# Decode-stream conv gate projection computed in token rows and transposed back, with two next-layer modulation loads issued earlier

A Trainium2 kernel in raw Bass, reviewed for correctness before it was run.

## The reference

~~~python
import math
import jax
import jax.numpy as jnp
from jax import lax
import numpy as np
D_MODEL = 1024
BATCH = 1
SEQ = 512
DEPTH = 2
DEC_BATCH = 1
DEC_SEQ = 64
PAST_LEN = 256
CHUNK = 64
N_HEADS = 4
HEAD_DIM = 64
V_DIM = 2 * HEAD_DIM
ATTN_WIDTH = N_HEADS * V_DIM
QK_COLS = N_HEADS * 2 * HEAD_DIM
ROT_DIM = HEAD_DIM // 4
ROPE_THETA = 500000.0
CONV_CH = D_MODEL - ATTN_WIDTH
CONV_WIDTH = 31
CONV_STATE = CONV_WIDTH - 1
MIX_WIDTH = ATTN_WIDTH + CONV_CH
IN_COLS = 2 * QK_COLS + ATTN_WIDTH + 2 * CONV_CH
N_EXPERTS = 16
N_GROUPS = 4
EXPERTS_PER_GROUP = N_EXPERTS // N_GROUPS
TOP_K = 2
D_EXPERT = D_MODEL // 2
DEEPNORM_ALPHA = (2 * DEPTH) ** 0.25
DEEPNORM_BETA = (8 * DEPTH) ** -0.25
Q_BLOCK = 128
LN_EPS = 1e-5
kernel_name = 'hymba_diffattn_conformer_conv_grouped_moe_stream'
def _layer_norm(x, g, b, eps=LN_EPS):
    xf = x.astype(jnp.float32)
    mu = jnp.mean(xf, -1, keepdims=True)
    var = jnp.mean(jnp.square(xf - mu), -1, keepdims=True)
    y = (xf - mu) * lax.rsqrt(var + eps) * g.astype(jnp.float32) + b.astype(jnp.float32)
    return y.astype(x.dtype)
def _rms_norm(x, g, eps=LN_EPS):
    xf = x.astype(jnp.float32)
    y = xf * lax.rsqrt(jnp.mean(xf * xf, -1, keepdims=True) + eps) * g.astype(jnp.float32)
    return y.astype(x.dtype)
def _partial_rope(x, pos):
    half = ROT_DIM // 2
    inv_freq = jnp.power(ROPE_THETA, -jnp.arange(half, dtype=jnp.float32) * 2.0 / ROT_DIM)
    ang = pos.astype(jnp.float32)[:, None] * inv_freq[None, :]
    cos = jnp.cos(ang)[None, :, None, None, :]
    sin = jnp.sin(ang)[None, :, None, None, :]
    xr = x[..., :ROT_DIM].astype(jnp.float32)
    x1, x2 = xr[..., :half], xr[..., half:]
    rot = jnp.concatenate([x1 * cos - x2 * sin, x2 * cos + x1 * sin], -1).astype(x.dtype)
    return jnp.concatenate([rot, x[..., ROT_DIM:]], -1)
def _diff_attend(q, k, v, lam, mask):
    s = jnp.einsum('bqhmd,bkhmd->bhmqk', q, k).astype(jnp.float32) * (HEAD_DIM ** -0.5)
    if mask is not None:
        s = jnp.where(mask, s, -jnp.inf)
    p = jax.nn.softmax(s, axis=-1)
    a = p[:, :, 0] - lam * p[:, :, 1]
    return jnp.einsum('bhqk,bkhe->bqhe', a.astype(v.dtype), v)
def _prompt_attention(q, k, v, lam):
    B, S = q.shape[0], q.shape[1]
    nb = S // Q_BLOCK
    qb = q.reshape(B, nb, Q_BLOCK, N_HEADS, 2, HEAD_DIM).transpose(1, 0, 2, 3, 4, 5)
    k_chunk = jnp.arange(S) // CHUNK
    def one_block(args):
        q_blk, i = args
        q_chunk = (i * Q_BLOCK + jnp.arange(Q_BLOCK)) // CHUNK
        mask = k_chunk[None, :] <= q_chunk[:, None]
        return _diff_attend(q_blk, k, v, lam, mask)
    out = lax.map(one_block, (qb, jnp.arange(nb)))
    return out.transpose(1, 0, 2, 3, 4).reshape(B, S, N_HEADS, V_DIM)
def _causal_depthwise_conv(u_pad, w, b):
    out = lax.conv_general_dilated(u_pad, w[:, None, :], window_strides=(1,), padding='VALID',
                                   dimension_numbers=('NWC', 'WIO', 'NWC'),
                                   feature_group_count=CONV_CH)
    return out + b
def _moe(h, w_router, b_router, w_gate, w_up, w_down):
    scores = jax.nn.softmax((h @ w_router).astype(jnp.float32), axis=-1)
    sel = scores + b_router.astype(jnp.float32)
    grp = sel.reshape(sel.shape[:-1] + (N_GROUPS, EXPERTS_PER_GROUP))
    group_score = lax.top_k(grp, TOP_K)[0].sum(-1)
    best_group = jnp.argmax(group_score, axis=-1)
    expert_group = jnp.arange(N_EXPERTS) // EXPERTS_PER_GROUP
    masked = jnp.where(expert_group == best_group[..., None], sel, -jnp.inf)
    _, idx = lax.top_k(masked, TOP_K)
    w_sel = jnp.take_along_axis(scores, idx, axis=-1)
    w_sel = w_sel / jnp.sum(w_sel, -1, keepdims=True)
    combine = jnp.sum(jax.nn.one_hot(idx, N_EXPERTS, dtype=jnp.float32) * w_sel[..., None], -2)
    hg = jnp.einsum('btd,edf->btef', h, w_gate)
    hu = jnp.einsum('btd,edf->btef', h, w_up)
    act = jax.nn.silu(hg) * hu * combine.astype(h.dtype)[..., None]
    return jnp.einsum('btef,efd->btd', act, w_down)
def _trunk_layer(x, c, pos, l, past_k, past_v, past_conv,
                 w_ada, b_ada, w_in, lambda_qk, subln_g, conv_w, conv_b, conv_ln_g, conv_ln_b,
                 w_out, ln1_g, ln1_b, ln2_g, ln2_b, w_router, b_router, w_gate, w_up, w_down):
    B, T = x.shape[0], x.shape[1]
    mod = jax.nn.silu(c) @ w_ada + b_ada
    sh_a, sc_a, g_a, sh_f, sc_f, g_f = jnp.split(mod[:, None, :], 6, axis=-1)
    h = x * (1.0 + sc_a) + sh_a
    proj = h @ w_in
    q, k, v, u = jnp.split(proj, [QK_COLS, 2 * QK_COLS, 2 * QK_COLS + ATTN_WIDTH], axis=-1)
    q = _partial_rope(q.reshape(B, T, N_HEADS, 2, HEAD_DIM), pos)
    k = _partial_rope(k.reshape(B, T, N_HEADS, 2, HEAD_DIM), pos)
    v = v.reshape(B, T, N_HEADS, V_DIM)
    lam_init = 0.8 - 0.6 * math.exp(-0.3 * l)
    lq = lambda_qk.astype(jnp.float32)
    lam = jnp.exp(jnp.sum(lq[0] * lq[1])) - jnp.exp(jnp.sum(lq[2] * lq[3])) + lam_init
    if past_k is None:
        o = _prompt_attention(q, k, v, lam)
        u_hist = jnp.zeros((B, CONV_STATE, CONV_CH), x.dtype)
    else:
        k_all = jnp.concatenate([past_k.astype(k.dtype), k], axis=1)
        v_all = jnp.concatenate([past_v.astype(v.dtype), v], axis=1)
        o = _diff_attend(q, k_all, v_all, lam, None)
        u_hist = past_conv
    o = (_rms_norm(o, subln_g) * (1.0 - lam_init)).reshape(B, T, ATTN_WIDTH)
    u_a, u_g = jnp.split(u, 2, axis=-1)
    glu = u_a * jax.nn.sigmoid(u_g)
    glu_pad = jnp.concatenate([u_hist.astype(glu.dtype), glu], axis=1)
    new_conv = glu_pad[:, -CONV_STATE:]
    cv = _causal_depthwise_conv(glu_pad, conv_w, conv_b)
    cv = jax.nn.silu(_layer_norm(cv, conv_ln_g, conv_ln_b))
    mix = jnp.concatenate([o, cv], axis=-1) @ w_out
    x = _layer_norm(DEEPNORM_ALPHA * x + g_a * mix, ln1_g, ln1_b)
    h = x * (1.0 + sc_f) + sh_f
    ffn = _moe(h, w_router, b_router, w_gate, w_up, w_down)
    x = _layer_norm(DEEPNORM_ALPHA * x + g_f * ffn, ln2_g, ln2_b)
    return x, k, v, new_conv
def setup_inputs(seed: int = 0) -> dict:
    key = jax.random.key(seed)
    ks = jax.random.split(key, 26)
    D = D_MODEL
    def nrm(k, shape, scale=1.0):
        return jax.random.normal(k, shape, jnp.float32) * scale
    return {
        'x_prompt': nrm(ks[0], (BATCH, SEQ, D)),
        'x_sample': nrm(ks[1], (DEC_BATCH, DEC_SEQ, D)),
        'cache_k': nrm(ks[2], (DEPTH, DEC_BATCH, PAST_LEN, N_HEADS, 2, HEAD_DIM)),
        'cache_v': nrm(ks[3], (DEPTH, DEC_BATCH, PAST_LEN, N_HEADS, V_DIM)),
        'state_conv': nrm(ks[4], (DEPTH, DEC_BATCH, CONV_STATE, CONV_CH), 0.5),
        'c_prompt': nrm(ks[5], (BATCH, D)),
        'c_sample': nrm(ks[6], (DEC_BATCH, D)),
        'w_ada': nrm(ks[7], (DEPTH, D, 6 * D), 0.5 * D ** -0.5),
        'b_ada': nrm(ks[8], (DEPTH, 6 * D), 0.02),
        'w_in': nrm(ks[9], (DEPTH, D, IN_COLS), D ** -0.5),
        'lambda_qk': nrm(ks[10], (DEPTH, 4, HEAD_DIM), 0.1),
        'subln_g': 1.0 + nrm(ks[11], (DEPTH, V_DIM), 0.02),
        'conv_w': nrm(ks[12], (DEPTH, CONV_WIDTH, CONV_CH), CONV_WIDTH ** -0.5),
        'conv_b': nrm(ks[13], (DEPTH, CONV_CH), 0.02),
        'conv_ln_g': 1.0 + nrm(ks[14], (DEPTH, CONV_CH), 0.02),
        'conv_ln_b': nrm(ks[15], (DEPTH, CONV_CH), 0.02),
        'w_out': nrm(ks[16], (DEPTH, MIX_WIDTH, D), DEEPNORM_BETA * MIX_WIDTH ** -0.5),
        'ln1_g': 1.0 + nrm(ks[17], (DEPTH, D), 0.02),
        'ln1_b': nrm(ks[18], (DEPTH, D), 0.02),
        'ln2_g': 1.0 + nrm(ks[19], (DEPTH, D), 0.02),
        'ln2_b': nrm(ks[20], (DEPTH, D), 0.02),
        'w_router': nrm(ks[21], (D, N_EXPERTS), D ** -0.5),
        'b_router': nrm(ks[22], (N_EXPERTS,), 0.01),
        'w_gate': nrm(ks[23], (DEPTH, N_EXPERTS, D, D_EXPERT), D ** -0.5),
        'w_up': nrm(ks[24], (DEPTH, N_EXPERTS, D, D_EXPERT), D ** -0.5),
        'w_down': nrm(ks[25], (DEPTH, N_EXPERTS, D_EXPERT, D), DEEPNORM_BETA * D_EXPERT ** -0.5),
    }
def reference(x_prompt, x_sample, cache_k, cache_v, state_conv, c_prompt, c_sample,
              w_ada, b_ada, w_in, lambda_qk, subln_g, conv_w, conv_b, conv_ln_g, conv_ln_b,
              w_out, ln1_g, ln1_b, ln2_g, ln2_b, w_router, b_router, w_gate, w_up, w_down):
    pos_p = jnp.arange(x_prompt.shape[1], dtype=jnp.int32)
    pos_s = PAST_LEN + jnp.arange(x_sample.shape[1], dtype=jnp.int32)
    xp, xs = x_prompt, x_sample
    k_p, v_p, cv_p, k_s, v_s, cv_s = [], [], [], [], [], []
    for l in range(DEPTH):
        lw = (w_ada[l], b_ada[l], w_in[l], lambda_qk[l], subln_g[l], conv_w[l], conv_b[l],
              conv_ln_g[l], conv_ln_b[l], w_out[l], ln1_g[l], ln1_b[l], ln2_g[l], ln2_b[l],
              w_router, b_router, w_gate[l], w_up[l], w_down[l])
        xp, kn, vn, cn = _trunk_layer(xp, c_prompt, pos_p, l, None, None, None, *lw)
        k_p.append(kn)
        v_p.append(vn)
        cv_p.append(cn)
        xs, kn, vn, cn = _trunk_layer(xs, c_sample, pos_s, l, cache_k[l], cache_v[l], state_conv[l], *lw)
        k_s.append(kn)
        v_s.append(vn)
        cv_s.append(cn)
    return (xp, xs, jnp.stack(k_p), jnp.stack(v_p), jnp.stack(cv_p),
            jnp.stack(k_s), jnp.stack(v_s), jnp.stack(cv_s))
_drawn_inputs = setup_inputs
def setup_inputs(seed=0):
    import zlib
    import numpy as np
    out = dict(_drawn_inputs(seed))
    spreads = {}
    factors = {'lambda_qk': 5.628,
     'subln_g': 31.154,
     'conv_b': 7.762,
     'conv_ln_g': 32.095,
     'conv_ln_b': 30.224}
    for name, (base, spread) in spreads.items():
        noise = np.random.default_rng([zlib.crc32(name.encode()), seed]).standard_normal(out[name].shape)
        drawn = base * np.exp(spread * noise) if base else spread * noise
        out[name] = jnp.asarray(drawn.astype(out[name].dtype))
    for name, factor in factors.items():
        out[name] = (out[name] * factor).astype(out[name].dtype)
    return out
~~~

## The kernel before

This version passed the check below.

Parts that the change does not touch are left out, as marked.

~~~python
import math
from contextlib import ExitStack
import concourse.bass as bass
import numpy as np
from concourse import mybir
ALU = mybir.AluOpType
ACT = mybir.ActivationFunctionType
F32 = mybir.dt.float32
I32 = mybir.dt.int32
AX_X = mybir.AxisListType.X
P = 128
D = 1024
DEPTH = 2
SEQ = 512
DEC = 64
PAST = 256
HEADS = 4
HD = 64
CONV = 512
TAPS = 31
STATE = TAPS - 1
EXPERTS = 16
GROUPS = 4
PER_GROUP = EXPERTS // GROUPS
TOP = 2
FE = 512
EPS = 1e-5
ALPHA = (2 * DEPTH) ** 0.25
SCALE = HD ** -0.5
NEG = -1e30
KD = D // P
NTOK = SEQ + DEC
TILES = 5
ROWS = [P, P, P, P, DEC]
COL = [0, 128, 256, 384, 512]
GAP = SEQ + STATE
MCOL = [0, 128, 256, 384, GAP]
ORDER = [0, 1, 2, 4, 3]
MW = 640
CW = GAP + DEC
HALF = CW // 2
GW = SEQ + DEC + 2 * STATE
KEYS_S = PAST + DEC
ADA_CHUNKS = 6 * D // 512
CHUNK_W = KD * 512
SLOTS = 6
ALL_SLOTS = SLOTS + 3
ADA_SLOTS = [[2, 3, 6, 8] * 3,
             [0, 1, 3, 4, 6, 3, 8, 2, 6, 3, 8, 2]]
ADA_BANK = [6, 4, 5]
XT_BANK = [0, 2, 4, 0, 2]
BUF_A, BUF_B, BUF_C = (0, 1, 2), (3, 4, 5), (6, 7, 8)
STREAMED = EXPERTS - 2
FIXED = 2
PARTS = 3
BLOCKS = [kind for g in range(2 * PARTS) for kind in (("s", 2 * g), ("s", 2 * g + 1), ("r", g))] + [("s", 12), ("s", 13)]
N_BLOCKS = len(BLOCKS)
T_COUNT, T_START, T_STREAM, T_RESIDENT, T_TILES, T_BASE = 0, 20, 40, 54, 56, 57
TM = 64
TILE = 32
Q = D // 4
MAX_TILES = 62
MIN_TILES = STREAMED + 4 * PARTS
ROOM = 96
LANDED = 16
def lam_init(layer):
    return 0.8 - 0.6 * math.exp(-0.3 * layer)
def build(nc, a):
    with ExitStack() as ctx:
        def sb(name, shape, dt=F32):
            return ctx.enter_context(nc.sbuf_tensor(name, shape, dt))
        def sem(name):
            return ctx.enter_context(nc.semaphore(name))
        mod_dram = nc.dram_tensor("mod_scratch", (2, 6 * D), F32, kind="Internal").ap()
        h_dram = nc.dram_tensor("h_scratch", (NTOK, D), F32, kind="Internal").ap()
        y_dram = nc.dram_tensor("y_scratch", (ROOM * TILE, D), F32, kind="Internal").ap()
        ring = sb("ring", [P, SLOTS * CHUNK_W])
        x = sb("x", [P, TILES, D])
        reg_m = sb("reg_m", [P, KD * MW])
        wide_q, wide_h, wide_v = HEADS * (NTOK + SEQ), KD * NTOK, HEADS * KEYS_S + TILES * 512 + 2 * 512
        reg_w = sb("reg_w", [P, wide_q + wide_h + wide_v])
        reg_q = reg_w[:, 0:wide_q]
        reg_h = reg_w[:, wide_q:wide_q + wide_h]
        reg_v = reg_w[:, wide_q + wide_h:]
        def slot(s):
            if s < SLOTS:
                return ring[:, s * CHUNK_W:(s + 1) * CHUNK_W]
            return (reg_q, reg_h, reg_v)[s - SLOTS][:, 0:CHUNK_W]
        def by_k(s):
            return slot(s).rearrange("p (k c) -> p k c", k=KD)
        def by_f(s):
            return slot(s).rearrange("p (k c) -> p k c", k=FE // P)
        def gate_up(buffer):
            first = buffer[0]
            both, apart = (ring[:, first * CHUNK_W:], CHUNK_W) if first < SLOTS else (reg_w, wide_q)
            return both[:, 0:2 * apart].rearrange("p (s c) -> p s c", s=2)
        o = 4 * CHUNK_W
        glu = ring[:, o:o + 4 * GW].rearrange("p (j c) -> p j c", j=4)
        o += 4 * GW
        qk_row = ring[:, o:o + 1024].rearrange("p (b c) -> p b c", b=2)
        square = ring[:, o:o + 512]
        o += 1024
        prob = ring[:, o:o + 2048].rearrange("p (b m c) -> p b m c", b=2, m=2)
        cache_k_row = ring[:, o:o + 1024].rearrange("p (b c) -> p b c", b=2)
        sig = ring[:, o + 1024:o + 1024 + 2 * NTOK].rearrange("p (b c) -> p b c", b=2)
        new_conv = ring[:, o + 1024:o + 2048].rearrange("p (b c) -> p b c", b=2)
        conv_at = o + 1024 + 2 * NTOK
        o += 2048
        attn = ring[:, o:o + 1024].rearrange("p (b c) -> p b c", b=2)
        o += 1024
        attn_t = ring[:, o:o + 1024].rearrange("p (b c) -> p b c", b=2)
        o += 1024
        out_row = ring[:, o:o + 512]
        odd_sum = ring[:, conv_at:conv_at + CW]
        assert conv_at + CW <= SLOTS * CHUNK_W
        assert o + 512 <= SLOTS * CHUNK_W
        h_t = reg_h[:, :].rearrange("p (k t) -> p k t", k=KD)
        gate_bc = reg_h[:, 0:2 * D].rearrange("p (s c) -> p s c", s=2)
        ln_g_bc = reg_h[:, 2 * D:3 * D]
        ln_b_bc = reg_h[:, 3 * D:4 * D]
        gate2_bc = slot(2)[:, 0:2 * D].rearrange("p (s c) -> p s c", s=2)
        ln2_g_bc = slot(2)[:, 2 * D:3 * D]
        ln2_b_bc = slot(2)[:, 3 * D:4 * D]
        route_t = [reg_h[:, 4096:4608].rearrange("p (k t) -> p k t", k=4),
                   reg_v[:, 4096:4608].rearrange("p (k t) -> p k t", k=4)]
        mix_t = reg_m[:, :].rearrange("p (k t) -> p k t", k=KD)
        mod_row = reg_m[:, 0:1536].rearrange("p (r c) -> p r c", r=3)
        zeros = reg_m[:, 4096:4096 + D]
        landing = [reg_m[:, at:at + Q] for at in (1536, 1536 + Q, 4352, 4352 + Q)]
        landing_of = {"s0": (0,), "s1": (1,), "r": (2, 3)}
        tok_t = [reg_m[:, 2048 + b * Q:2048 + (b + 1) * Q].rearrange("p (k t) -> p k t", k=KD) for b in range(2)]
        silu_g = [reg_m[:, 2560 + b * P:2560 + (b + 1) * P] for b in range(2)]
        act_row = [reg_m[:, 2816 + b * P:2816 + (b + 1) * P] for b in range(2)]
# ... lines 134 to 162 left out
        part_slots = reg_m[:, o + 1022:o + 1028].rearrange("p (r q) -> p r q", r=2)
        assert o + 1028 <= KD * MW
        tile_hot = reg_m[:, o - 896 + 224:o - 896 + 224 + TOP * TILES * MAX_TILES].rearrange("p (n a) -> p n a", n=TOP * TILES)
        assert TOP * TILES * MAX_TILES <= 672
# ... lines 167 to 226 left out
        pair = [ctx.enter_context(nc.psum_tensor(f"pair{i}", [P, 2, 512], F32)) for i in range(4)]
# ... lines 228 to 293 left out
        std_done = sem("std_done")
        h_ready = sem("h_ready")
        h_out = [sem("h_out0"), sem("h_out1")]
        route_t_mm = sem("route_t_mm")
        route_t_done = sem("route_t_done")
        logit_mm = sem("logit_mm")
        logit_max = sem("logit_max")
        logit_exp = sem("logit_exp")
        mask_ready = sem("mask_ready")
        prefix_ready = sem("prefix_ready")
        rank_mm = sem("rank_mm")
        table_ready = sem("table_ready")
        slots_ready = sem("slots_ready")
        hot_ready = sem("hot_ready")
        slot_mm = sem("slot_mm")
        index_ready = sem("index_ready")
        index_now = sem("index_now")
        gathered = {c: sem(f"gathered_{c}") for c in landing_of}
        turned = {c: sem(f"turned_{c}") for c in landing_of}
        tok_done = sem("tok_done")
        up_mm = sem("up_mm")
        silu_done = sem("silu_done")
        act_done = sem("act_done")
        act_t_done = sem("act_t_done")
        y_mm = sem("y_mm")
        y_done = sem("y_done")
        y_out = sem("y_out")
        picked_in = [sem(f"picked_in{b}") for b in range(4)]
        picked_read = sem("picked_read")
        gated2 = sem("gated2")
        pick_scaled = sem("pick_scaled")
        var2_done = sem("var2_done")
        std2_done = sem("std2_done")
        x_done = sem("x_done")
        final_out = sem("final_out")
        dve_step = sem("dve_step")
        pool_step = sem("pool_step")
        y_zeroed = sem("y_zeroed")
        pe_held = sem("pe_held")
        pool_held = sem("pool_held")
        n_setup = 5
        xt_per, pr_per, rope_per, qt_per, at_per = 2 * TILES, 3 * TILES, 2 * TILES, 2 * TILES + 2, TILES * HEADS
        block = ctx.enter_context(nc.Block())
        def picks_landed(eng, l, t):
            eng.wait_ge(picked_in[t % 4], TOP * LANDED * ((1 if t % 4 else 2) * l + t // 4 + 1))
        def block_of_table(eng, k):
            return (eng.value_load(table[0:1, T_COUNT + k:T_COUNT + k + 1], min_val=1, max_val=NTOK // TILE if BLOCKS[k][0] == 's' else NTOK // (2 * TILE)),
                    eng.value_load(table[0:1, T_START + k:T_START + k + 1], min_val=0, max_val=MAX_TILES - 1))
        def kind_of(k):
# ... lines 343 to 354 left out
        def _(sp):
# ... lines 356 to 360 left out
            def load(s, dst, src, longest=65536):
# ... lines 362 to 366 left out
                in_flight.append((s, LANDED * fills[s]))
            def load_ada(l, n):
                w_ada = a["w_ada"][l].rearrange("(k p) c -> p k c", p=P)
                load(ADA_SLOTS[l][n], by_k(ADA_SLOTS[l][n]), w_ada[:, :, n * 512:(n + 1) * 512])
            def load_in(l, s, c):
                w_in = a["w_in"][l].rearrange("(k p) c -> p k c", p=P)
# ... lines 373 to 377 left out
            for l in range(DEPTH):
                if l == 0:
# ... lines 380 to 388 left out
                    sp.dma_start(x[:, 0:4, :], a["x_prompt"][0].rearrange("(t p) d -> p t d", p=P)).then_inc(x_in, LANDED)
                    sp.dma_start(x[0:DEC, 4, :], a["x_sample"][0]).then_inc(x_in, LANDED)
                    sp.dma_start(eps[:, :], a["eps"]).then_inc(setup_in, LANDED)
                    sp.dma_start(plan[:, :], a["plan"].rearrange("a c -> (a c)").partition_broadcast(P)).then_inc(setup_in, LANDED)
# ... lines 393 to 415 left out
                w_out = a["w_out"][l].rearrange("(k p) c -> p k c", p=P)
                load(1, by_k(1), w_out[:, :, 0:512])
                sp.wait_ge(proj_mm, pr_per * l + TILES)
                load(2, by_k(2), w_out[:, :, 512:1024])
                def up_rows(name, e):
                    return a[name][l].rearrange("e (p k) c -> p e k c", p=P)[:, e, :, :]
                def load_k(s, src):
                    load(s, by_k(s).unsqueeze(1), src, 4096)
                def load_f(s, e):
                    load(s, by_f(s).unsqueeze(1), up_rows("w_down", e), 4096)
# ... lines 426 to 429 left out
                sp.wait_ge(proj_mm, pr_per * l + 2 * TILES)
                load_k(3, up_rows("w_gate", slice(0, 1)))
                sp.wait_ge(out_t_mm, TILES * (l + 1))
                sp.wait_ge(out_t_done, TILES * (l + 1))
                sp.wait_ge(conv_t_done, 4 * (l + 1))
                load_k(4, up_rows("w_up", slice(0, 1)))
                load_f(5, slice(0, 1))
                sp.wait_ge(h_ready, TILES * (l + 1))
                load_k(6, up_rows("w_gate", slice(1, 2)))
                load_k(7, up_rows("w_up", slice(1, 2)))
                sp.wait_ge(h_out[0], 3 * LANDED * (l + 1))
                sp.wait_ge(h_out[1], 2 * LANDED * (l + 1))
                sp.wait_ge(route_t_mm, 2 * TILES * (l + 1))
                load_f(8, slice(1, 2))
                sp.wait_ge(table_ready, l + 1)
                base = sp.value_load(table[0:1, T_BASE:T_BASE + 1], min_val=0, max_val=DEPTH * MAX_TILES)
                def block_passed(kind, n):
                    at = T_START + BLOCKS.index((kind, n)) + 1
                    sp.wait_ge(y_mm, base + sp.value_load(table[0:1, at:at + 1], min_val=1, max_val=MAX_TILES - 1) + 1)
                for r in range(2):
                    res = sp.value_load(table[0:1, T_RESIDENT + r:T_RESIDENT + r + 1], min_val=0, max_val=EXPERTS - 1)
                    if r == 0:
                        sp.wait_ge(mixout_mm, TILES * (l + 1))
                    else:
                        block_passed("r", PARTS - 1)
                    load_expert(BUF_A, bass.ds(res, 1))
                    for n in range(2 if r == 0 else 8, 8 if r == 0 else STREAMED):
                        e = sp.value_load(table[0:1, T_STREAM + n:T_STREAM + n + 1], min_val=0, max_val=EXPERTS - 1)
                        block_passed("s", n - 2)
                        load_expert((BUF_B, BUF_C)[n % 2], bass.ds(e, 1))
                        if n == 3 and l + 1 < DEPTH:
                            load_b_ada(l + 1)
                            load_small(sp, l + 1)
                block_passed("r", 2 * PARTS - 1)
                for s in range(2):
                    sp.dma_start(gate2_bc[:, s, :], mod_dram[s, 5 * D:6 * D].partition_broadcast(P)).then_inc(bc2_in, LANDED)
                sp.dma_start(ln2_g_bc, a["ln2_g"][l].partition_broadcast(P)).then_inc(bc2_in, LANDED)
                sp.dma_start(ln2_b_bc, a["ln2_b"][l].partition_broadcast(P)).then_inc(bc2_in, LANDED)
                if l + 1 < DEPTH:
                    block_passed("s", STREAMED - 2)
                    for t in range(2):
                        picks_landed(sp, l, t)
                    load_ada(l + 1, 0)
                    load_ada(l + 1, 1)
                    load_ada(l + 1, 2)
                    load_ada(l + 1, 3)
                    for t in range(2, 4):
                        picks_landed(sp, l, t)
                    sp.wait_ge(ada_mm, 3 * (l + 1) + 1)
                    load_in(l + 1, 0, 3)
                    load_in(l + 1, 1, 4)
                    load_ada(l + 1, 4)
                    load_ada(l + 1, 5)
            for t in range(TILES):
                sp.wait_ge(x_done, TILES * (DEPTH - 1) + t + 1)
                dst = a["y_sample"][0] if t == 4 else a["y_prompt"][0, t * P:(t + 1) * P, :]
                sp.dma_start(dst, x[0:ROWS[t], t, :]).then_inc(final_out, LANDED)
            sp.wait_ge(final_out, TILES * LANDED)
        @block.gpsimd
        def _(pool):
            steps = [0]
            def seq(ins):
                steps[0] += 1
                ins.then_inc(pool_step, 1)
                pool.wait_ge(pool_step, steps[0])
            seq(pool.memset(ident[:, :], 0.0))
            seq(pool.affine_select(out=ident[:, :], in_=ident[:, :], compare_op=ALU.not_equal, fill=1.0,
                                   base=0, pattern=[[-1, P]], channel_multiplier=1))
            seq(pool.memset(ones[:, :], 1.0))
# ... lines 499 to 510 left out
            for l in range(DEPTH):
                if l == 0:
                    pool.wait_ge(glu_done, 1)
                    pool.dma_start(y_dram[MIN_TILES * TILE:MAX_TILES * TILE, :].rearrange("(n p) d -> p n d", p=P),
                                   zeros.unsqueeze(1).to_broadcast([P, (MAX_TILES - MIN_TILES) * TILE // P, D])).then_inc(y_zeroed, LANDED)
# ... lines 516 to 525 left out
                pool.wait_ge(new_conv_ready, 2 * (l + 1))
                pool.dma_start(a["conv_prompt"][l, 0], new_conv[0:STATE, 0, :]).then_inc(new_conv_out, LANDED)
                pool.dma_start(a["conv_sample"][l, 0], new_conv[0:STATE, 1, :]).then_inc(new_conv_out, LANDED)
                for t in range(TILES):
                    i = TILES + t
# ... lines 531 to 597 left out
                pool.wait_ge(s, n * LANDED)
        @block.scalar
        def _(act):
            A = nc.scalar.activation
            act.sem_inc(y_done, 1)
            act.sem_inc(y_out, LANDED)
            act.wait_ge(c_in, 2 * LANDED)
            A(c_silu[:, :], c_row[:, :], ACT.Silu).then_inc(c_silu_ready, 1)
            def lambda_exp(l):
                act.wait_ge(lam_ready, 2 * l + 1)
                A(lam_e[:, 2:4], lam_e[:, 0:2], ACT.Exp).then_inc(lam_exp, 1)
            lambda_exp(0)
            for l in range(DEPTH):
                act.wait_ge(cols_ready, l + 1)
                for t in range(TILES):
                    r, s = ROWS[t], t // 4
                    act.wait_ge(xt_mm, xt_per * l + 2 * t + 2)
                    for k in range(4):
                        ins = A(h_t[:, 4 + k, COL[t]:COL[t] + r], bank(XT_BANK[t] + 1)[:, k * P:k * P + r], ACT.Identity,
                                bias=cols[:, 16 * s + 4 + k:16 * s + 5 + k], scale=cols[:, 16 * s + 12 + k:16 * s + 13 + k])
                    ins.then_inc(ht_act, 1)
                for j in range(4):
                    act.wait_ge(u_mm, 4 * l + j + 1)
                    if j >= 2:
                        act.wait_ge(glu_done, 4 * l + j - 1)
                    A(sig[:, j % 2, 0:SEQ], bank(2 * (j % 2) + 1), ACT.Sigmoid)
                    A(sig[:, j % 2, SEQ:NTOK], bank(6 + j % 2)[:, DEC:2 * DEC], ACT.Sigmoid).then_inc(sig_done, 1)
                def leave_t(i):
                    act.wait_ge(qk_t_mm, qt_per * l + i + 1)
                    kind, t = i // TILES, i % TILES
                    r = ROWS[t] if kind < 2 else P
                    if kind == 0:
                        dst = q_t[:, :, COL[t]:COL[t] + r]
                    elif kind == 1 and t < 4:
                        dst = k_t[:, :, t * P:t * P + r]
                    elif kind == 1:
                        dst = ks_t[:, :, PAST:KEYS_S]
                    else:
                        dst = ks_t[:, :, t * P:t * P + P]
                    src = bank(4 + i % 2).rearrange("p (h t) -> p h t", h=HEADS)[:, :, 0:r]
                    A(dst, src, ACT.Copy).then_inc(qk_t_done, 1)
                def leave_rows(out, src, t):
                    if t < 4:
                        return A(out, src, ACT.Copy)
                    for hf in range(2):
                        ins = A(out[:, hf * 2 * P:(hf + 1) * 2 * P], src[hf * DEC:(hf + 1) * DEC, 0:2 * P], ACT.Copy)
                    return ins
                if l:
                    act.wait_ge(picked_read, TILES * l)
                for i in range(3 * TILES):
# ... lines 648 to 660 left out
                    if i == 2:
                        for b in range(2):
                            act.wait_ge(new_conv_mm, 2 * l + b + 1)
                            A(new_conv[0:STATE, b, :], bank(6 + b)[0:STATE, :], ACT.Copy).then_inc(new_conv_ready, 1)
                    if i == TILES + 1:
                        for j in range(4):
                            act.wait_ge(centred, 4 * l + j + 1)
                            A(glu[:, j, 0:CW], mix_t[:, 4 + j, 0:CW], ACT.Square).then_inc(squared, 1)
                    if i == TILES + 3:
                        act.wait_ge(conv_stat_mm, 2 * l + 2)
                        A(glu[:, 0, 0:CW].rearrange("p (b c) -> p b c", b=2), pair[3][:, :, 0:HALF], ACT.Sqrt,
                          bias=eps[:, :]).then_inc(conv_std, 1)
                    if i == 2 * TILES + 2:
# ... lines 674 to 725 left out
                for t in range(TILES + 2):
# ... lines 727 to 730 left out
                    if t >= 2:
                        u = t - 2
                        r = ROWS[ORDER[u]]
                        for hf in range(2):
                            act.wait_ge(route_t_mm, 2 * (TILES * l + u) + hf + 1)
                            if u >= 1:
                                act.wait_ge(logit_mm, TILES * l + u)
                            A(route_t[hf][:, :, 0:r],
                              bank(4 + hf).rearrange("p (k t) -> p k t", k=4)[:, :, 0:r], ACT.Copy).then_inc(route_t_done, 1)
                act.wait_ge(logit_max, l + 1)
                A(score[:, :, :], logits[:, :, :], ACT.Exp).then_inc(logit_exp, 1)
# ... lines 742 to 786 left out
        def _(dve):
            V = nc.vector
# ... lines 789 to 810 left out
            def statistics(out, src, r):
                for hf in range(2):
                    seq(V.bn_stats(stats[0:r, hf, :], src[:, hf * 512:hf * 512 + 512]))
                return V.bn_aggr(out, stats[0:r, :, :])
            def add_bias(l, n):
# ... lines 816 to 823 left out
            def prepare_columns(l):
# ... lines 825 to 831 left out
                by_stream = cols[:, 0:32].rearrange("p (s k) -> p s k", s=2)
                seq(V.tensor_scalar(by_stream[:, :, 8:16], by_stream[:, :, 8:16], 1.0, None, ALU.add))
                seq(V.tensor_scalar(cols[:, 44:45], cols[:, 44:45], 1.0 - lam_init(l), None, ALU.mult))
                seq(V.memset(glu[:, :, 0:STATE], 0.0))
                V.tensor_copy(glu[:, :, STATE + SEQ:STATE + SEQ + STATE],
                              cols[:, 192:312].rearrange("p (j t) -> p j t", j=4)).then_inc(cols_ready, 1)
            prepare_lambda(0)
            prepare_columns(0)
            for l in range(DEPTH):
                for t in range(TILES):
                    r, s = ROWS[t], t // 4
                    dve.wait_ge(xt_mm, xt_per * l + 2 * t + 1)
                    if t == 0:
                        dve.wait_ge(cols_ready, l + 1)
                    for k in range(4):
                        ins = V.tensor_scalar(h_t[:, k, COL[t]:COL[t] + r], bank(XT_BANK[t])[:, k * P:k * P + r],
                                              cols[:, 16 * s + 8 + k:16 * s + 9 + k], cols[:, 16 * s + k:16 * s + k + 1],
                                              ALU.mult, ALU.add)
                    ins.then_inc(ht_dve, 1)
                def gate(j):
                    dve.wait_ge(sig_done, 4 * l + j + 1)
                    V.tensor_tensor(glu[:, j, STATE:STATE + SEQ], bank(2 * (j % 2)), sig[:, j % 2, 0:SEQ], ALU.mult)
                    V.tensor_tensor(glu[:, j, GW - DEC:GW], bank(6 + j % 2)[:, 0:DEC], sig[:, j % 2, SEQ:NTOK],
                                    ALU.mult).then_inc(glu_done, 1)
                def rotate(i):
                    t, r = i % TILES, ROWS[i % TILES]
                    dve.wait_ge(proj_act, pr_per * l + i + 1)
                    src = qk_row[0:r, i % 2, :].rearrange("p (g c) -> p g c", g=8)
                    cos = rope[0:r, t, 0:16].unsqueeze(1).to_broadcast([r, 8, 16])
                    sin = rope[0:r, t, 16:32].unsqueeze(1).to_broadcast([r, 8, 16])
                    V.tensor_tensor(rope_t[0:r, 0, :, :], src[:, :, 0:16], cos, ALU.mult)
                    V.tensor_tensor(rope_t[0:r, 1, :, 0:8], src[:, :, 8:16], sin[:, :, 0:8], ALU.mult)
                    seq(V.tensor_tensor(rope_t[0:r, 1, :, 8:16], src[:, :, 0:8], sin[:, :, 8:16], ALU.mult))
                    V.tensor_tensor(src[:, :, 0:16],
                                    rope_t[0:r, 0, :, :], rope_t[0:r, 1, :, :], ALU.add).then_inc(proj_rope, 1)
                    dve.wait_ge(proj_rope, rope_per * l + i + 1)
                for j in range(4):
                    if j < 3:
                        gate(j)
                    dve.wait_ge(glu_done, 4 * l + j + 1)
                    acc = mix_t[:, 4 + j, 0:CW]
                    tap = cols[:, 64 + TAPS * j:64 + TAPS * (j + 1)]
                    if j == 2 and l == 0:
                        dve.wait_ge(y_zeroed, LANDED)
                    V.tensor_scalar(acc, glu[:, j, 0:CW], tap[:, 0:1], cols[:, 32 + j:33 + j], ALU.mult, ALU.add).then_inc(conv_step, 1)
                    if l or j:
                        dve.wait_ge(conv_done, 4 * l + j)
                    V.tensor_scalar(odd_sum, glu[:, j, 1:1 + CW], tap[:, 1:2], None, ALU.mult).then_inc(conv_step, 1)
                    for w in range(2, TAPS):
                        dve.wait_ge(conv_step, TAPS * (4 * l + j) + w - 1)
                        out = odd_sum if w % 2 else acc
                        V.scalar_tensor_tensor(out=out, in0=glu[:, j, w:w + CW], scalar=tap[:, w:w + 1], in1=out,
                                               op0=ALU.mult, op1=ALU.add).then_inc(conv_step, 1)
                        if j == 2 and w == 22:
                            gate(3)
                        if j == 3 and w % 8 == 4:
                            rotate(w // 8)
                    dve.wait_ge(conv_step, TAPS * (4 * l + j + 1))
# ... lines 890 to 892 left out
                for i in range(4, 2 * TILES):
# ... lines 894 to 899 left out
                    if i == TILES + 4:
                        dve.wait_ge(conv_std, l + 1)
                        seq(V.reciprocal(glu[:, 1, 0:CW], glu[:, 0, 0:CW]))
                        for j in range(4):
                            V.tensor_tensor(mix_t[:, 4 + j, 0:CW], mix_t[:, 4 + j, 0:CW], glu[:, 1, 0:CW], ALU.mult).then_inc(conv_normed, 1)
                def maxima(i):
                    t, b = i // 4, i % 2
# ... lines 907 to 1024 left out
                seq(V.tensor_tensor(mask_g, mask_g, group_rank.unsqueeze(2).to_broadcast([P, TILES * GROUPS, PER_GROUP]), ALU.mult))
                V.memset(mask[DEC:P, 4, :], 0.0).then_inc(mask_ready, 1)
                dve.wait_ge(mask_ready, l + 1)
                V.memset(prefix[:, 0, :], 0.0)
# ... lines 1029 to 1160 left out
                def turn_tokens(c, turn, at):
# ... lines 1162 to 1164 left out
                    for b in buffers:
                        V.transpose(tok_t[b % 2], landing[b].rearrange("p (j k) -> p k j", k=KD)).then_inc(tok_done, 1)
                    dve.wait_ge(tok_done, i + len(buffers) + 1)
                    dve.sem_inc(turned[c], 1)
# ... lines 1169 to 1217 left out
        def _(pe):
# ... lines 1219 to 1226 left out
            pe.wait_ge(c_silu_ready, 1)
            tr(bank(7)[:, 0:16], c_silu[:, :], ident[0:16, 0:16]).then_inc(c_mm, 1)
            pe.wait_ge(c_ready, 1)
            def modulation(l, n):
                s4 = ADA_SLOTS[l][4 * n:4 * n + 4]
                if l == 0 and n == 0:
                    pe.wait_ge(ada_first, 4 * LANDED)
                else:
                    for s in s4:
                        weights(s)
                for k in range(KD):
                    if l == 0 and n == 0 and k == 4:
                        for s in s4:
                            weights(s)
                    for j in range(4):
                        ins = mm(bank(ADA_BANK[n])[32 * j:32 * j + 32, :], c_t[:, k, :], by_k(s4[j])[:, k, :],
                                 start=(k == 0), stop=(k == KD - 1))
                ins.then_inc(ada_mm, 1)
            def columns(l):
                pe.wait_ge(mod_ready, 3 * l + 1)
                for b in range(4):
                    tr(bank(5)[:, b * P:(b + 1) * P], mod_row[:, 0, b * P:(b + 1) * P], ident[:, :])
                pe.wait_ge(small_in, 7 * LANDED * (l + 1))
                c = bank(4)
                tr(c[:, 32:45], vec_row[:, :], ident[0:13, 0:13])
                tr(c[:, 45:64], ident[0:19, :], ident[0:19, 0:19])
                for j in range(4):
                    tr(c[:, 64 + TAPS * j:64 + TAPS * (j + 1)], conv_w_row[:, j * P:(j + 1) * P], ident[0:TAPS, 0:TAPS])
                tr(c[:, 188:192], ident[0:4, :], ident[0:4, 0:4])
                for j in range(4):
                    ins = tr(c[:, 192 + STATE * j:192 + STATE * (j + 1)], state_row[:, j * P:(j + 1) * P], ident[0:STATE, 0:STATE])
                ins.then_inc(cols_mm, 1)
            modulation(0, 0)
            columns(0)
            for l in range(DEPTH):
                if l == 0:
                    pe.wait_ge(x_in, 2 * LANDED)
                else:
                    pe.wait_ge(gated2, TILES * l)
                for t in range(TILES):
                    r = ROWS[t]
                    if l:
                        pe.wait_ge(x_done, TILES * (l - 1) + t + 1)
                    for hf in range(2):
                        if hf == 0 and t == 2:
                            pe.wait_ge(cols_ready, l + 1)
                        if t > 2:
                            pe.wait_ge((ht_dve, ht_act)[hf], TILES * l + t - 2)
                        for k in range(4):
                            c0 = (4 * hf + k) * P
                            ins = tr(bank(XT_BANK[t] + hf)[:, k * P:k * P + r], x[0:r, t, c0:c0 + P], ident[0:r, 0:r])
                        ins.then_inc(xt_mm, 1)
                pe.wait_ge(ht_dve, TILES * (l + 1))
                pe.wait_ge(ht_act, TILES * (l + 1))
                weights(0)
                weights(1)
                for j in range(4):
                    if j >= 2:
                        pe.wait_ge(glu_done, 4 * l + j - 1)
                    for part, s in ((1, 1), (0, 0)):
                        for k in range(KD):
                            mm(bank(2 * (j % 2) + part), by_k(s)[:, k, j * P:(j + 1) * P], h_t[:, k, 0:SEQ],
                               start=(k == 0), stop=(k == KD - 1))
                        for k in range(KD):
                            ins = mm(bank(6 + j % 2)[:, part * DEC:(part + 1) * DEC], by_k(s)[:, k, j * P:(j + 1) * P],
                                     h_t[:, k, SEQ:NTOK], start=(k == 0), stop=(k == KD - 1))
                    ins.then_inc(u_mm, 1)
                    if j in (0, 2):
                        modulation(l, 1 + j // 2)
                def project_rows(out, t, k, s):
                    rows, flags = h_t[:, k, COL[t]:COL[t] + ROWS[t]], dict(start=(k == 0), stop=(k == KD - 1))
                    if t < 4:
                        return mm(out, rows, by_k(s)[:, k, :], **flags)
                    for hf in range(2):
                        ins = mm(out[hf * DEC:(hf + 1) * DEC, 0:2 * P], rows, by_k(s)[:, k, hf * 2 * P:(hf + 1) * 2 * P], **flags)
                    return ins
                def project(i):
                    t, r, s = i % TILES, ROWS[i % TILES], (2, 3, 0)[i // TILES]
                    if t == 0:
                        weights(s)
                    if i < 4:
                        pe.wait_ge(glu_done, 4 * l + 4)
                    else:
                        pe.wait_ge(proj_act, pr_per * l + i - 3)
                    for k in range(KD):
                        ins = project_rows(bank(i % 4), t, k, s)
                    ins.then_inc(proj_mm, 1)
                def turn(i):
# ... lines 1315 to 1327 left out
                    for h in range(HEADS):
                        ins = tr(bank(4 + i % 2)[:, h * P:h * P + r], src[:, h * P:(h + 1) * P], ident[0:r, 0:r])
                    ins.then_inc(qk_t_mm, 1)
                if l == 0:
                    pe.wait_ge(setup_in, n_setup * LANDED)
                for i in range(3 * TILES):
# ... lines 1334 to 1337 left out
                    if i == 2:
                        for b, c0 in enumerate((SEQ, GW - STATE)):
                            for j in range(4):
                                ins = tr(bank(6 + b)[0:STATE, j * P:(j + 1) * P], glu[:, j, c0:c0 + STATE], ident[:, :])
                            ins.then_inc(new_conv_mm, 1)
                    if i == TILES:
                        pe.wait_ge(conv_done, 4 * (l + 1))
                        pe.wait_ge(new_conv_ready, 2 * (l + 1))
                        for b in range(2):
                            for j in range(4):
                                ins = mm(pair[3][:, b, 0:HALF], conv_mean[:, :], mix_t[:, 4 + j, b * HALF:(b + 1) * HALF],
                                         start=(j == 0), stop=(j == 3))
                        ins.then_inc(conv_stat_mm, 1)
# ... lines 1351 to 1427 left out
                for at in range(TILES + 3):
# ... lines 1429 to 1453 left out
                    if 2 <= at < TILES + 2:
# ... lines 1455 to 1457 left out
                        for hf in range(2):
                            if n >= 1:
                                pe.wait_ge(route_t_done, 2 * (TILES * l + n - 1) + hf + 1)
                            for k in range(4):
                                c0 = (4 * hf + k) * P
# ... lines 1463 to 1467 left out
                mm(bank(7)[:, 0:80], ones[:, :], prefix[:, 0:5, :].rearrange("p t e -> p (t e)"), start=False, stop=True)
                mm(bank(7)[:, 80:96], ones[:, :], prefix[:, 5, :], start=True, stop=True).then_inc(rank_mm, 1)
                pe.wait_ge(hot_ready, l + 1)
                for n in range(TOP * TILES):
# ... lines 1472 to 1537 left out
_INS = ["x_prompt", "x_sample", "cache_k", "cache_v", "state_conv", "c_prompt", "c_sample", "w_ada", "b_ada", "w_in",
        "lambda_qk", "subln_g", "conv_w", "conv_b", "conv_ln_g", "conv_ln_b", "w_out", "ln1_g", "ln1_b", "ln2_g", "ln2_b",
        "w_router", "b_router", "w_gate", "w_up", "w_down"]
_OUTS = [("y_prompt", (1, SEQ, D)), ("y_sample", (1, DEC, D)),
# ... lines 1542 to 1556 left out
def kernel(**inputs):
# ... lines 1558 to 1562 left out
    for name in _INS + list(constants):
        v = np.ascontiguousarray(constants[name] if name in constants else inputs[name])
        arrays[f"in_{name}"] = v
        aps[name] = nc.dram_tensor(f"in_{name}", v.shape, F32, kind="ExternalInput").ap()
    for name, shape in _OUTS:
        aps[name] = nc.dram_tensor(f"out_{name}", shape, F32, kind="ExternalOutput").ap()
# ... lines 1569 to 1572 left out
~~~

## The change

The 64 decode tokens previously cost sixteen narrow matmuls in each of the four u-projection trips. Here they become the stationary operand once per layer: each half of the 512 u_a and u_g channels goes to its own 64-partition half of banks 6 and 7. ScalarE takes the sigmoid, VectorE multiplies, and four TensorE transposes put the result back in channel order for the convolution. SyncE also issues the first two modulation weight loads of the next layer as soon as the resident buffers are free.

~~~diff
--- before.py
+++ after.py
@@ -102,8 +102,9 @@
         o += 1024
         prob = ring[:, o:o + 2048].rearrange("p (b m c) -> p b m c", b=2, m=2)
         cache_k_row = ring[:, o:o + 1024].rearrange("p (b c) -> p b c", b=2)
         sig = ring[:, o + 1024:o + 1024 + 2 * NTOK].rearrange("p (b c) -> p b c", b=2)
+        dec_row = sig[:, 1, 0:2 * P]
         new_conv = ring[:, o + 1024:o + 2048].rearrange("p (b c) -> p b c", b=2)
         conv_at = o + 1024 + 2 * NTOK
         o += 2048
         attn = ring[:, o:o + 1024].rearrange("p (b c) -> p b c", b=2)
@@ -311,8 +312,12 @@
         gathered = {c: sem(f"gathered_{c}") for c in landing_of}
         turned = {c: sem(f"turned_{c}") for c in landing_of}
         tok_done = sem("tok_done")
         up_mm = sem("up_mm")
+        dec_mm = sem("dec_mm")
+        dec_sig = sem("dec_sig")
+        dec_row_done = sem("dec_row_done")
+        dec_t_mm = sem("dec_t_mm")
         silu_done = sem("silu_done")
         act_done = sem("act_done")
         act_t_done = sem("act_t_done")
         y_mm = sem("y_mm")
@@ -465,13 +470,13 @@
                     sp.dma_start(gate2_bc[:, s, :], mod_dram[s, 5 * D:6 * D].partition_broadcast(P)).then_inc(bc2_in, LANDED)
                 sp.dma_start(ln2_g_bc, a["ln2_g"][l].partition_broadcast(P)).then_inc(bc2_in, LANDED)
                 sp.dma_start(ln2_b_bc, a["ln2_b"][l].partition_broadcast(P)).then_inc(bc2_in, LANDED)
                 if l + 1 < DEPTH:
+                    load_ada(l + 1, 0)
+                    load_ada(l + 1, 1)
                     block_passed("s", STREAMED - 2)
                     for t in range(2):
                         picks_landed(sp, l, t)
-                    load_ada(l + 1, 0)
-                    load_ada(l + 1, 1)
                     load_ada(l + 1, 2)
                     load_ada(l + 1, 3)
                     for t in range(2, 4):
                         picks_landed(sp, l, t)
@@ -615,14 +620,15 @@
                     for k in range(4):
                         ins = A(h_t[:, 4 + k, COL[t]:COL[t] + r], bank(XT_BANK[t] + 1)[:, k * P:k * P + r], ACT.Identity,
                                 bias=cols[:, 16 * s + 4 + k:16 * s + 5 + k], scale=cols[:, 16 * s + 12 + k:16 * s + 13 + k])
                     ins.then_inc(ht_act, 1)
+                act.wait_ge(dec_mm, l + 1)
+                A(dec_row, bank(7)[:, 0:2 * P], ACT.Sigmoid).then_inc(dec_sig, 1)
                 for j in range(4):
                     act.wait_ge(u_mm, 4 * l + j + 1)
                     if j >= 2:
                         act.wait_ge(glu_done, 4 * l + j - 1)
-                    A(sig[:, j % 2, 0:SEQ], bank(2 * (j % 2) + 1), ACT.Sigmoid)
-                    A(sig[:, j % 2, SEQ:NTOK], bank(6 + j % 2)[:, DEC:2 * DEC], ACT.Sigmoid).then_inc(sig_done, 1)
+                    A(sig[:, j % 2, 0:SEQ], bank(2 * (j % 2) + 1), ACT.Sigmoid).then_inc(sig_done, 1)
                 def leave_t(i):
                     act.wait_ge(qk_t_mm, qt_per * l + i + 1)
                     kind, t = i // TILES, i % TILES
                     r = ROWS[t] if kind < 2 else P
@@ -849,11 +855,13 @@
                                               ALU.mult, ALU.add)
                     ins.then_inc(ht_dve, 1)
                 def gate(j):
                     dve.wait_ge(sig_done, 4 * l + j + 1)
-                    V.tensor_tensor(glu[:, j, STATE:STATE + SEQ], bank(2 * (j % 2)), sig[:, j % 2, 0:SEQ], ALU.mult)
-                    V.tensor_tensor(glu[:, j, GW - DEC:GW], bank(6 + j % 2)[:, 0:DEC], sig[:, j % 2, SEQ:NTOK],
-                                    ALU.mult).then_inc(glu_done, 1)
+                    V.tensor_tensor(glu[:, j, STATE:STATE + SEQ], bank(2 * (j % 2)), sig[:, j % 2, 0:SEQ], ALU.mult).then_inc(glu_done, 1)
+                dve.wait_ge(dec_sig, l + 1)
+                V.tensor_tensor(dec_row, dec_row, bank(6)[:, 0:2 * P], ALU.mult).then_inc(dec_row_done, 1)
+                dve.wait_ge(dec_t_mm, l + 1)
+                V.tensor_copy(glu[:, :, GW - DEC:GW], bank(6)[:, 0:4 * DEC].rearrange("p (j c) -> p j c", j=4))
                 def rotate(i):
                     t, r = i % TILES, ROWS[i % TILES]
                     dve.wait_ge(proj_act, pr_per * l + i + 1)
                     src = qk_row[0:r, i % 2, :].rearrange("p (g c) -> p g c", g=8)
@@ -1279,18 +1287,27 @@
                 pe.wait_ge(ht_dve, TILES * (l + 1))
                 pe.wait_ge(ht_act, TILES * (l + 1))
                 weights(0)
                 weights(1)
+                for part, s in ((1, 1), (0, 0)):
+                    for k in range(KD):
+                        for hf in range(2):
+                            ins = mm(bank(6 + part)[hf * DEC:(hf + 1) * DEC, 0:2 * P], h_t[:, k, SEQ:NTOK],
+                                     by_k(s)[:, k, hf * 2 * P:(hf + 1) * 2 * P], start=(k == 0), stop=(k == KD - 1))
+                ins.then_inc(dec_mm, 1)
                 for j in range(4):
                     if j >= 2:
                         pe.wait_ge(glu_done, 4 * l + j - 1)
                     for part, s in ((1, 1), (0, 0)):
                         for k in range(KD):
-                            mm(bank(2 * (j % 2) + part), by_k(s)[:, k, j * P:(j + 1) * P], h_t[:, k, 0:SEQ],
-                               start=(k == 0), stop=(k == KD - 1))
-                        for k in range(KD):
-                            ins = mm(bank(6 + j % 2)[:, part * DEC:(part + 1) * DEC], by_k(s)[:, k, j * P:(j + 1) * P],
-                                     h_t[:, k, SEQ:NTOK], start=(k == 0), stop=(k == KD - 1))
+                            ins = mm(bank(2 * (j % 2) + part), by_k(s)[:, k, j * P:(j + 1) * P], h_t[:, k, 0:SEQ],
+                                     start=(k == 0), stop=(k == KD - 1))
+                        if j == 0 and part == 1:
+                            pe.wait_ge(dec_row_done, l + 1)
+                            for c in range(4):
+                                half = slice(c // 2 * DEC, (c // 2 + 1) * DEC)
+                                tr_ins = tr(bank(6)[:, c * DEC:(c + 1) * DEC], dec_row[half, c % 2 * P:(c % 2 + 1) * P], ident[half, half])
+                            tr_ins.then_inc(dec_t_mm, 1)
                     ins.then_inc(u_mm, 1)
                     if j in (0, 2):
                         modulation(l, 1 + j // 2)
                 def project_rows(out, t, k, s):
~~~

## The check

The check is the build for the chip, then a run in the instruction-level simulator with its race detector on. The run must end, and the outputs must be finite and agree with the reference within bounds. The ways it can end:

A. it passes
B. a data race: two accesses to the same memory (SBUF, PSUM or DRAM) that nothing orders, a PSUM bank conflict among them
C. a semaphore race: a wait that different increments can meet, or an increment or clear that is not ordered with a wait and can change what the wait sees
D. deadlock or hang: instructions wait on each other for ever, whether the build finds the cycle, the simulator stops, or the run times out
E. NaN or inf turns up in an output or on the way
F. wrong values: finite, but they differ from the reference by more than the check allows
G. a read of memory that was never written or still holds another tile's data, or an access out of bounds
H. the build refuses the kernel: no space, an operand or instruction that the hardware rules do not allow, or a check of the builder such as low-precision accumulation
I. the chip stops the program with an error

## The review, before the run

**Least trusted: the four transposes into bank 6.** They read `dec_row[half, ...]` with `ident[half, half]`.
- For c = 0, 1 the operands start at partition 0. For c = 2, 3 they start at partition 64. These are two different 64-row tiles of the PE array.
- All four write `bank(6)[:, c * DEC:(c + 1) * DEC]`, which is 128 partitions of one bank, 64 fp32 columns each. Nothing stands between c = 1 and c = 2.
- The Trainium skill's PSUM page says different row tiles may not access one bank at the same time and that software must keep them apart. It reports a collision from four fp32 columns upward, and disjoint columns do not help.
- The TensorE page says matmuls on different row groups overlap with starts about 4 ns apart. In-order completion therefore does not separate the writes.
- The visible older transposes all start at partition 0. The older half-bank writes (`out[hf * DEC:(hf + 1) * DEC, 0:2 * P]`) are column tiles over all 128 rows, which is allowed.
- No line closes this. The open question is whether the race detector models it.

**Layout.** Safe. Row hf*64+token, column q holds channel hf*256+q. Transpose c takes half c//2 and columns (c%2)*128, so it yields channel block c. The copy's `"p (j c) -> p j c"` matches `glu[:, :, GW - DEC:GW]`, which is 572:636. Slot 1 (gate) goes to bank 7 and slot 0 to bank 6, as `Sigmoid` on bank 7 expects.

**Accumulation.** Safe. The hf groups interleave over k in one bank but in different quadrants, as `project_rows` already does. All of `[:, 0:256]` is written before either read.

**Banks 6 and 7.**
- ScalarE reads bank 7 after `dec_mm`. VectorE reads bank 6 after `dec_sig`.
- TensorE rewrites bank 6 only after `dec_row_done`. VectorE reads it again after `dec_t_mm`.
- The next writers are the `new_conv` transposes, behind `pe.wait_ge(glu_done, 4 * l + 4)`.
- On entry, earlier readers are behind `c_ready`, `mod_ready` and, in layer 1, `x_done` for every tile.

**`dec_row` aliases `sig[:, 1]`.** ScalarE overwrites it at j = 1 after u_mm 4l+2. TensorE issued the transposes before the j = 0 `u_mm`, and they waited for VectorE's in-place multiply. Ordered.

**`glu` tails.** The copy precedes `gate(0)` on VectorE. The `glu_done` wait before each convolution covers it, by the same in-order rule the old two-instruction gate used. The tails of all j are now written early, but `modulation(1, 0)` has already finished with slot 4.

**Counts.** `dec_mm`, `dec_sig`, `dec_row_done` and `dec_t_mm` each rise once per layer and are awaited at l + 1. `sig_done`, `glu_done` and `u_mm` still rise four times per layer.

**Deadlock.** None found. TensorE finishes j = 0 part 1, then waits for VectorE, which needs only `dec_sig`, which needs only `dec_mm`.

**Moved loads.** `load_ada(1, 0)` and `load_ada(1, 1)` fill slots 0 and 1, both in `BUF_A`. `block_passed("r", 2 * PARTS - 1)` already frees that buffer, and the line before reuses slot 2 on the same authority. Slots 3 and 4 remain behind `block_passed("s", STREAMED - 2)`. The pick waits only show that gathers landed, so they could not have protected pick buffers in slots 0 or 1. Fill order within each slot is unchanged.

**Numerics and rules.** The fp32 arithmetic is the same. The multiply has one PSUM input. Operand pairs share their start partition, and K = 64 at partition 64 is a legal tile.

Everything except the row-tile pair is closed by a wait. If the detector treats TensorE as strictly serial, this passes.

Chances: A 0.43, B 0.45, C 0.02, D 0.02, E 0.01, F 0.03, G 0.01, H 0.02, I 0.01.

Forecast: B.

## The result

The version failed with a data race.

~~~text
PsumBankConflict: PSUM bank conflict (core 0): PE WRITE(pair3) and the earlier PE WRITE(pair3) both use PSUM bank 6, partitions 0-31, and nothing orders them: the earlier instruction is PE instruction #130 and engine PE is only synchronized with PE instructions through #120. PSUM collision: two Tensor Engine matmuls from different row tiles (stationary operands at SBUF partitions 0 and 64, tiling mode 64x128) write the same PSUM bank quadrant (partitions 0-127 and 0-127) without ordering. The PE array runs different row tiles of one tiling mode concurrently; on trn2 this is NRT error 1004 (PSUM_COLLISION) at 4 or more fp32 columns per matmul and silently wrong sums at 1-2 columns. Order the two with a semaphore wait, or put them on different banks. (neuron-cc's scheduler fences such pairs, in a pass concourse does not run; Tile serializes the accesses to each PSUM bank.)
Prior Instruction I-12025 :  PE Matmult out=[dt.float32@pair3_set+64:[[1024, 128], [1, 64]]] in=[dt.float32@ident_set:[[128, 64], [1, 64]], dt.float32@ring_set+21680:[[24576, 64], [1, 128]]] start_tensor_calc=True stop_tensor_calc=True is_transpose=True tile_size=(64, 128) tile_position=(0, 0) 
Current Instruction I-12026 :  PE Matmult out=[dt.float32@pair3_set+128:[[1024, 128], [1, 64]]] in=[dt.float32@ident_set+8256:[[128, 64], [1, 64]], dt.float32@ring_set+1594416:[[24576, 64], [1, 128]]] start_tensor_calc=True stop_tensor_calc=True is_transpose=True tile_size=(64, 128) tile_position=(64, 0) 
~~~

## The repair

A later version passed the same check. Against the failing version:

~~~diff
--- before.py
+++ after.py
@@ -854,19 +854,20 @@
                                               cols[:, 16 * s + 8 + k:16 * s + 9 + k], cols[:, 16 * s + k:16 * s + k + 1],
                                               ALU.mult, ALU.add)
                     ins.then_inc(ht_dve, 1)
                 def gate(j):
                     dve.wait_ge(sig_done, 4 * l + j + 1)
                     V.tensor_tensor(glu[:, j, STATE:STATE + SEQ], bank(2 * (j % 2)), sig[:, j % 2, 0:SEQ], ALU.mult).then_inc(glu_done, 1)
                 dve.wait_ge(dec_sig, l + 1)
                 V.tensor_tensor(dec_row, dec_row, bank(6)[:, 0:2 * P], ALU.mult).then_inc(dec_row_done, 1)
                 dve.wait_ge(dec_t_mm, l + 1)
-                V.tensor_copy(glu[:, :, GW - DEC:GW], bank(6)[:, 0:4 * DEC].rearrange("p (j c) -> p j c", j=4))
+                for c in range(2):
+                    V.tensor_copy(glu[:, 2 * c:2 * c + 2, GW - DEC:GW], bank(6 + c)[:, 0:2 * DEC].rearrange("p (j c) -> p j c", j=2))
                 def rotate(i):
                     t, r = i % TILES, ROWS[i % TILES]
                     dve.wait_ge(proj_act, pr_per * l + i + 1)
                     src = qk_row[0:r, i % 2, :].rearrange("p (g c) -> p g c", g=8)
                     cos = rope[0:r, t, 0:16].unsqueeze(1).to_broadcast([r, 8, 16])
                     sin = rope[0:r, t, 16:32].unsqueeze(1).to_broadcast([r, 8, 16])
                     V.tensor_tensor(rope_t[0:r, 0, :, :], src[:, :, 0:16], cos, ALU.mult)
                     V.tensor_tensor(rope_t[0:r, 1, :, 0:8], src[:, :, 8:16], sin[:, :, 0:8], ALU.mult)
                     seq(V.tensor_tensor(rope_t[0:r, 1, :, 8:16], src[:, :, 0:8], sin[:, :, 8:16], ALU.mult))
@@ -1299,19 +1300,19 @@
                         pe.wait_ge(glu_done, 4 * l + j - 1)
                     for part, s in ((1, 1), (0, 0)):
                         for k in range(KD):
                             ins = mm(bank(2 * (j % 2) + part), by_k(s)[:, k, j * P:(j + 1) * P], h_t[:, k, 0:SEQ],
                                      start=(k == 0), stop=(k == KD - 1))
                         if j == 0 and part == 1:
                             pe.wait_ge(dec_row_done, l + 1)
                             for c in range(4):
                                 half = slice(c // 2 * DEC, (c // 2 + 1) * DEC)
-                                tr_ins = tr(bank(6)[:, c * DEC:(c + 1) * DEC], dec_row[half, c % 2 * P:(c % 2 + 1) * P], ident[half, half])
+                                tr_ins = tr(bank(6 + c // 2)[:, c % 2 * DEC:(c % 2 + 1) * DEC], dec_row[half, c % 2 * P:(c % 2 + 1) * P], ident[half, half])
                             tr_ins.then_inc(dec_t_mm, 1)
                     ins.then_inc(u_mm, 1)
                     if j in (0, 2):
                         modulation(l, 1 + j // 2)
                 def project_rows(out, t, k, s):
                     rows, flags = h_t[:, k, COL[t]:COL[t] + ROWS[t]], dict(start=(k == 0), stop=(k == KD - 1))
                     if t < 4:
                         return mm(out, rows, by_k(s)[:, k, :], **flags)
                     for hf in range(2):
~~~

## Which parts matter

Each of these was run through the same check:

- only the part of the repair at lines 863 to 863 (from `V.tensor_copy(glu[:, :, GW - DEC:GW], bank(6)[:, 0:4 * DEC].rearrange(`) of the failing version: failed with a data race, as before
- only the part of the repair at lines 1308 to 1308 (from `tr_ins = tr(bank(6)[:, c * DEC:(c + 1) * DEC], dec_row[half, c % 2 * P`) of the failing version: gave wrong values ("output 0 (1, 512, 1024): relative error 1.744e-06 (under 2e-2 is asked for); farthest at (0, 99, 549): -1.5480424165725708 for -1.5480177402496338 / output 1 (1, 64, 1024): relative error 7.580e-01 (under 2e-2 is asked for); farthest at (0, 26, 618): 3.4493837356567383 for -6.749502182006836 / output 2 (2, 1, 512, 4, 2, 64): relative error 1.191e-06 (under 2e-2 is asked for); farthest at (1, 0, 27, 2, 0, 16): -1.427672028541565 for -1.4276821613311768")

## Why

**The fault.** The cause is the new transpose loop on TensorE:

`tr_ins = tr(bank(6)[:, c * DEC:(c + 1) * DEC], dec_row[half, c % 2 * P:(c % 2 + 1) * P], ident[half, half])`

`half` is `slice(c // 2 * DEC, (c // 2 + 1) * DEC)`. For c = 0 and 1 it is partitions 0 to 63, and for c = 2 and 3 it is partitions 64 to 127. Two 64-row tiles of the PE array are therefore used in turn. All four transposes write all 128 partitions of one bank, in four separate runs of 64 columns.

**How the message comes about.** `ring` has 6 × 4096 = 24576 columns. `dec_row` is `sig[:, 1, 0:2 * P]`, which starts at column 16384 + 4 × 636 + 1024 + 1024 + 576 = 21552.
- The prior instruction reads `ring_set+21680`, which is 21552 + 128 on partition 0, and writes `pair3_set+64`. That is c = 1, at `tile_position=(0, 0)`.
- The current one reads `ring_set+1594416`, which is 64 × 24576 + 21552, and writes `pair3_set+128`. Its `ident_set+8256` is 64 × 128 + 64. That is c = 2, at `tile_position=(64, 0)`.

Nothing stands between the two in the loop. The last wait before it is `pe.wait_ge(dec_row_done, l + 1)`, and it comes before all four transposes. The column ranges 64 to 127 and 128 to 191 do not overlap, but the conflict is over the bank and its partitions, so this does not help. The pairs (0, 1) and (2, 3) each stay in one row tile, so c = 2 after c = 1 is where the row tile changes.

**The repair.** The changed transpose line writes `bank(6 + c // 2)[:, c % 2 * DEC:(c % 2 + 1) * DEC]`. The lower row tile now writes only bank 6 and the upper one only bank 7. They may still run together, but no longer on one bank. This removes the conflict itself; it does not merely quiet the check. Bank 7 is free by then. ScalarE's sigmoid read it before raising `dec_sig`, VectorE's multiply waits for `dec_sig`, and TensorE waits for `dec_row_done`.

The changed copy reads two channel blocks from each bank. It makes no difference to the race: run alone, it failed with a data race as before.

The transpose line run alone gave wrong values instead. The old copy still reads columns 128 to 255 of bank 6, which the transposes no longer write. By the code those columns still hold the ungated u_a product in token rows, and they go into `glu` blocks 2 and 3 of the decode tail. This fits output 1, the decode stream, being off by 7.580e-01 while the prompt output is close. Both lines are needed: one cures the race and the other follows the new layout.

The repair leaves the moved `load_ada` calls, the ScalarE sigmoid, the decode matmuls and the new semaphores as they were, and that version passed. They have nothing to do with this failure.

The tool stopped in layer 0's trip. Counted from one, the printed TensorE code issues 1 + 32 + 15 + 40 + 32 = 120 transposes and matmuls up to the one that raises `dec_mm`, the #120 of the message. Eight u_g matmuls and c = 0 follow, so #130 is c = 1 of layer 0.

**Not settled.** Keeping bank 6 and putting a semaphore wait between c = 1 and c = 2, which the message also offers, was not run.

## On a chip

It would do harm on a chip as well. The Trainium skill's PSUM page reports that two TensorE writes from different row tiles of one tiling mode into one bank and quadrant raise error 1004 at four or more fp32 columns per matmul, and these transposes write 64 columns each. The tool message says the same; no run on a chip is shown.

## The review in hindsight

The review was right in the letter, the place and the mechanism. The deciding step was to take the start partition of each transpose's operands, 0 for c = 0 and 1 and 64 for c = 2 and 3, and to treat these as two row tiles writing one bank. It then noted that "Nothing stands between c = 1 and c = 2", which is the pair the tool named. It also refused two easy excuses, in-order completion and disjoint columns.

It separated this from the older half-bank writes, such as those of `project_rows`, which use all 128 rows and differ in output partitions. That comparison keeps a reader from accepting the new loop as an old pattern.

The forecast was nearly even between A and B. The remaining doubt was whether the race detector models row tiles, which no line of the kernel could answer. The checks it closed elsewhere agree with the repaired version, which changed only the transpose line and the copy after it, and passed. No real flaw stands out.

## What to carry to other kernels

When TensorE operands begin at different SBUF partitions with fewer than 128 rows, work out the row tile of each instruction and list the PSUM bank it writes. Writes from two row tiles of one tiling mode need different banks or quadrants, or between them a wait that covers the earlier write or an explicit drain; program order on the one engine and disjoint columns are not enough. When outputs are moved to another bank, change every reader in the same step: here the bank move alone cured the race and gave wrong values.
